# A change to a kernel

A Trainium2 kernel in Tile. Each change is traced through the code before it is run; then its result is given, and at the end why.

## The inputs

From the reference program:

~~~python
D_MODEL = 1024
BATCH = 1
SEQ = 1024
DEPTH = 1
CHUNK = 64
EPS = 1e-6
CONV_CH = D_MODEL
CONV_WIDTH = 31
SGU_CH = D_MODEL
SGU_GROUPS = 8
SGU_GROUP_CH = SGU_CH // SGU_GROUPS
SGU_BLOCK = 128
IN_WIDTH = 2 * CONV_CH + 2 * SGU_CH + 2 * D_MODEL
PEER_HEADS = 8
PEER_N_KEYS = 128
PEER_N_EXPERTS = PEER_N_KEYS * PEER_N_KEYS
PEER_TOPK = 16
PEER_D_KEY = 256
PEER_D_HALF = PEER_D_KEY // 2
PEER_TOKEN_BLOCK = 128
kernel_name = "hybrid_conv_sgu_peer_adaln_block"
_drawn_inputs = setup_inputs
def setup_inputs(seed: int = 0) -> dict:
    key = jax.random.key(seed)
    ks = jax.random.split(key, 24)
    f32 = jnp.float32
    L, D = DEPTH, D_MODEL
    def nrm(k, shape, scale):
        return jax.random.normal(k, shape, f32) * scale
    return {
        "x": nrm(ks[0], (BATCH, SEQ, D), 1.0),
        "c": nrm(ks[1], (BATCH, D), 1.0),
        "w_ada": nrm(ks[2], (L, D, 6 * D), 0.5 * D ** -0.5),
        "b_ada": nrm(ks[3], (L, 6 * D), 0.01),
        "g_norm1": 1.0 + nrm(ks[4], (L, D), 0.02),
        "w_in": nrm(ks[5], (L, D, IN_WIDTH), D ** -0.5),
        "conv_dw_w": nrm(ks[6], (L, CONV_WIDTH, CONV_CH), CONV_WIDTH ** -0.5),
        "conv_dw_b": nrm(ks[7], (L, CONV_CH), 0.01),
        "conv_ln_g": 1.0 + nrm(ks[8], (L, CONV_CH), 0.02),
        "conv_ln_b": nrm(ks[9], (L, CONV_CH), 0.01),
        "w_conv_out": nrm(ks[10], (L, CONV_CH, D), CONV_CH ** -0.5),
        "sgu_ln_g": 1.0 + nrm(ks[11], (L, SGU_CH), 0.02),
        "sgu_ln_b": nrm(ks[12], (L, SGU_CH), 0.01),
        "w_spatial": nrm(ks[13], (L, SGU_GROUPS, SGU_BLOCK, SGU_BLOCK), SGU_BLOCK ** -0.5),
        "b_spatial": 1.0 + nrm(ks[14], (L, SGU_GROUPS, SGU_BLOCK), 0.02),
        "w_sgu_out": nrm(ks[15], (L, SGU_CH, D), SGU_CH ** -0.5),
        "w_out": nrm(ks[16], (L, D, D), D ** -0.5),
        "g_norm2": 1.0 + nrm(ks[17], (L, D), 0.02),
        "w_query": nrm(ks[18], (L, D, PEER_HEADS * PEER_D_KEY), D ** -0.5),
        "sub_keys": nrm(ks[19], (L, PEER_HEADS, 2, PEER_N_KEYS, PEER_D_HALF), PEER_D_HALF ** -0.5),
        "expert_u": nrm(ks[20], (L, PEER_N_EXPERTS, D), D ** -0.5),
        "expert_v": nrm(ks[21], (L, PEER_N_EXPERTS, D), 1.0),
        "g_final": 1.0 + nrm(ks[22], (D,), 0.02),
    }
def setup_inputs(seed=0):
    import zlib
    import numpy as np
    out = dict(_drawn_inputs(seed))
    spreads = {}
    factors = {'g_norm1': 3.98,
     'conv_dw_b': 64.0,
     'conv_ln_g': 200.0,
     'conv_ln_b': 200.0,
     'sgu_ln_g': 99.017,
     'sgu_ln_b': 200.0,
     'b_spatial': 85.835,
     'g_final': 22.046,
     'g_norm2': 46.895}
    for name, (base, spread) in spreads.items():
        noise = np.random.default_rng([zlib.crc32(name.encode()), seed]).standard_normal(out[name].shape)
        drawn = base * np.exp(spread * noise) if base else spread * noise
        out[name] = jnp.asarray(drawn.astype(out[name].dtype))
    for name, factor in factors.items():
        out[name] = (out[name] * factor).astype(out[name].dtype)
    return out
~~~

## The kernel

This version passes the check below. Parts that the changes do not touch are left out, as marked.

~~~python
from contextlib import ExitStack
import concourse.bass as bass
import concourse.tile as tile
from concourse import mybir
from concourse.masks import make_identity
F32 = mybir.dt.float32
F32R = mybir.dt.float32r
BF16 = mybir.dt.bfloat16
I32 = mybir.dt.int32
U32 = mybir.dt.uint32
AF = mybir.ActivationFunctionType
OP = mybir.AluOpType
AX = mybir.AxisListType
P = 128
D = 1024
J = D // P
T = 1024
EPS = 1e-6
CW = 31
H = 8
K = 16
NEG = -3.0e38
NDT = 5
NA = T // P - NDT
NB = NDT * P
PIECE = NB // 2
BLOCKS = [(0,3),(3,2),(5,3)]
TC = 32
NCH = NB // TC
NST = 6
NRAW = 2
NSO = 2
NPG = 3
SACT = 0.7
NTK = 4
GI = 4
PATTERN = "rpprp" * 2
PRE = 4
RG = 160
RP = 1
NK = 6
NGB = 6
NZ = 4
LEAD = 1.0
DLEAD = 0.3
WSLACK = 7.0
ASLACK = 3.0
DSLACK = 1.0
DLAG = 1.0
def size(ap):
    n = 1
    for s in ap.shape[1:]:
        n *= s
    return n
class Plan:
    LAT = {"pe": 0.62, "dve": 0.15, "act": 0.16, "pool": 0.08, "dma": 0.9}
    def __init__(self, nc):
        self.nc = nc
        self.t = {"pe": 0.0, "dve": 0.0, "act": 0.0, "pool": 0.0, "dma": 0.0, "sp": 0.0}
        self.regs, self.rings = {}, {}
        self.bg, self.tasks, self.epoch = [], [], 0
        self.table = 0
        self.lead = LEAD
        self.late = False
    @property
    def now(self):
        return self.t["pe"]
    def _rec(self, ap):
# ... lines 69 to 83 left out
    def _span(ap):
        dims = list(ap.ap)
        if ap.tensor.shape[0] == P and dims[0][0] >= 1 and len(dims) > 1:
            dims = dims[1:]
            lo = ap.offset % max(1, ap.ap[0][0])
        else:
            lo = ap.offset
        return lo, lo + sum((c - 1) * s for s, c in dims) + 1
    def ready(self, ap, eng=None, write=False):
        base, w, r = self._rec(ap)
        lo, hi = self._span(ap)
        t = base
        for d in ((w, r) if write else (w,)):
            for (a, b, e), x in d.items():
                if x > t and a < hi and lo < b and not (e == eng and (write or e == "pe")):
                    t = x
        return t
    def op(self, eng, cost, outs, ins):
        t = self.t[eng]
        who = "dma" if eng == "sp" else eng
        for ap in ins:
            t = max(t, self.ready(ap, eng))
        for ap in outs:
            t = max(t, self.ready(ap, who, True))
        self.t[eng] = end = t + cost
        if eng == "sp":
            self.t["dma"] = end = max(end + 0.65, self.t["dma"]) + self.xfer
            eng = "dma"
        x = end + self.LAT[eng]
        for ap in ins:
            r = self._rec(ap)[2]
            r[self._span(ap) + (eng,)] = x
        for ap in outs:
            _, w, r = self._rec(ap)
            lo, hi = self._span(ap)
            for d in (w, r):
                for k in [k for k in d if lo <= k[0] and k[1] <= hi]:
                    del d[k]
            w[(lo, hi, eng)] = x
        return x
    def mm(self, ps, w, x, start, stop):
        n = size(x)
        self.nc.tensor.matmul(ps, w, x, start=start, stop=stop)
        if w.dtype == F32:
            c = max(n / 600, 0.213)
        elif w.dtype == BF16:
            c = max(n, 64) / 2400 + 0.0025
        else:
            c = max(n, 256) / 2400 + 0.0025
        return self.op("pe", c, [ps], [w, x])
    def tr(self, ps, x, ident):
        self.nc.tensor.transpose(ps, x, ident)
        return self.op("pe", 0.11, [ps], [x])
    def _v(self, outs, ins, n, f=1.0):
        return self.op("dve", (n * f + 66) / 960, outs, ins)
    def tt(self, out, a, b, op, f=1.0):
        self.nc.vector.tensor_tensor(out=out, in0=a, in1=b, op=op)
        return self._v([out], [a, b], size(out), f)
    def ts(self, out, a, s1, s2, op0, op1=None, f=0.5):
        if op1 is None:
            self.nc.vector.tensor_scalar(out, a, s1, s2, op0=op0)
        else:
            self.nc.vector.tensor_scalar(out, a, s1, s2, op0=op0, op1=op1)
        aps = [s for s in (s1, s2) if hasattr(s, "tensor")]
        return self.op("dve", (size(out) * f + 66) / 960 + 0.061 * len(aps), [out], [a] + aps)
    def stt(self, out, a, s, b, op0, op1, accum_out=None):
        kw = {} if accum_out is None else {"accum_out": accum_out}
        self.nc.vector.scalar_tensor_tensor(out, a, s, b, op0=op0, op1=op1, **kw)
        aps = [s] if hasattr(s, "tensor") else []
        return self.op("dve", (size(out) + 66) / 960 + 0.061 * len(aps), [out] + list(kw.values()), [a, b] + aps)
    def vcopy(self, out, a):
        self.nc.vector.tensor_copy(out, a)
        return self._v([out], [a], size(out), 0.5)
    def recip(self, x):
        self.nc.vector.reciprocal(x, x)
        return self._v([x], [x], size(x) * 4)
    def reduce(self, out, x, axis=AX.X):
        self.nc.vector.tensor_reduce(out=out, in_=x, op=OP.add, axis=axis)
        return self._v([out], [x], size(x))
    def act(self, out, a, func, accum_out=None, **kw):
        aps = [kw[k] for k in ("bias", "scale") if hasattr(kw.get(k), "tensor")]
        if accum_out is not None:
            self.nc.scalar.activation(out, a, func, accum_out=accum_out, **kw)
        else:
            self.nc.scalar.activation(out, a, func, **kw)
        sets = {AF.Sqrt: 1, AF.Sigmoid: 2, AF.Silu: 3, AF.Gelu_apprx_tanh: 4, AF.Exp: 5}
        load = sets.get(func, self.table) != self.table
        self.table = sets.get(func, self.table)
        return self.op("act", (size(out) + 112) / 1200 + 0.093 * len(aps) + 1.3 * load,
                       [out] + ([] if accum_out is None else [accum_out]), [a] + aps)
    def acopy(self, out, a):
        self.nc.scalar.copy(out, a)
        return self.op("act", (size(out) + 112) / 1200, [out], [a])
    def ew(self, out, a, b, op, slack=0.0):
        n = size(out)
        r = max(self.ready(x) for x in (a, b))
        r = max(r, self.ready(out, None, True))
        v = max(self.t["dve"], r) + n / 960
        g = max(self.t["pool"], r) + n * 2.25e-3
        if g < max(v, self.now + slack):
            self.nc.gpsimd.tensor_tensor(out=out, in0=a, in1=b, op=op)
            return self.op("pool", 0.13 + n * 2.13e-3, [out], [a, b])
        return self.tt(out, a, b, op)
    def sub(self, out, a, b, slack=0.0):
        return self.ew(out, a, b, OP.subtract, slack)
    def split(self, hi, lo, x, slack=0.0):
        yield self.ready(x)
        yield self.acopy(hi, x)
        yield self.sub(lo, x, hi.bitcast(F32), slack)
    def gathered(self, out, idx):
        t = self.op("pool", 1.04, [out], [idx])
        self.t["dma"] = max(t + 0.6, self.t["dma"]) + 1.456
        w = self._rec(out)[1]
        for k in w:
            w[k] = self.t["dma"] + self.LAT["dma"]
    def store(self, out, src):
        if not self.late:
            return self.load(out, src)
        self.nc.gpsimd.dma_start(out, src)
        x = self.op("pool", 1.0, [], [src])
        self.t["dma"] = x = max(x + 0.65, self.t["dma"]) + size(src) * 4 * src.shape[0] / 360e3
        self._rec(src)[2][self._span(src) + ("dma",)] = x + self.LAT["dma"]
        self._rec(out)[1][self._span(out) + ("dma",)] = x + self.LAT["dma"]
    def load(self, out, src):
        self.nc.sync.dma_start(out, src)
        self.xfer = size(out) * 4 * out.shape[0] / 360e3
        ok = lambda x: hasattr(x.tensor, "tag_meta")
        return self.op("sp", 0.45, [out] if ok(out) else [], [src] if ok(src) else [])
    def add(self, gen, urgent=False, free=False):
        g = [gen, 0.0, False, -1 if free else 0 if urgent else 1]
        self.bg.append(g)
        return g
    def task(self, gen):
        g = [gen, 0.0, True, self.epoch]
        self.tasks.append(g)
        self.step(g)
        return g
    def step(self, g):
        if not self.alive(g) or g[0].gi_running:
            return
        r = next(g[0], "end")
        if r == "end":
            (self.tasks if g[2] else self.bg).remove(g)
        else:
            g[1] = r or 0.0
# ... lines 229 to 245 left out
    def alive(self, g):
        return g in (self.tasks if g[2] else self.bg)
    def drain(self, gs, also=()):
        while any(self.alive(g) for g in gs):
            for g in sorted((g for g in (*gs, *also) if self.alive(g)), key=lambda g: g[1]):
                self.step(g)
                for x in list(self.tasks):
                    if x[1] <= self.t["dve"] and self.alive(x):
                        self.step(x)
    def flush(self, age=0):
        self.drain([g for g in self.tasks if g[3] <= self.epoch - age and g[3] >= 0])
def build(ctx, tc, I, O):
    nc = tc.nc
    out = O["out"]
    pl = Plan(nc)
    ctx.enter_context(tc.manual_schedule())
    dram = ctx.enter_context(tc.tile_pool(name="dram", bufs=1, space=bass.MemoryType.DRAM))
    rows_d = dram.tile([4, D], F32, name="rows_d")
    h1_d = dram.tile([T, D], F32, name="h1_d")
    n2_d = dram.tile([T - NB, D], F32, name="n2_d")
    n2t_d = dram.tile([P, J, NB], F32, name="n2t_d")
    sc_d = dram.tile([T, 16 * P], F32, name="sc_d")
    g_d = dram.tile([NCH, P, P * TC], F32, name="g_d")
    e_d = dram.tile([NA, P, P], I32, name="e_d")
    ga_d = dram.tile([NA, P, P], F32, name="ga_d")
    cst = ctx.enter_context(tc.tile_pool(name="cst", bufs=1))
    ident = cst.tile([P, P], F32, name="ident")
    make_identity(nc, ident)
    eps = cst.tile([P, 1], F32, name="eps")
    nc.vector.memset(eps, EPS)
    io16 = cst.tile([P, K, K], BF16, name="io16")
    nc.gpsimd.iota(io16, pattern=[[1, K], [0, K]], base=0, channel_multiplier=0,
                   allow_small_or_imprecise_dtypes=True)
    iorep = cst.tile([P, P, NTK], BF16, name="iorep")
# ... lines 280 to 282 left out
    def route(rp, t, dst):
        vals = rp.tile([P, H, 2, K], F32, name="vals", tag="vals")
        idx = rp.tile([P, H, 2, K], U32, name="idx", tag="idx")
# ... lines 286 to 299 left out
        def fetch(q):
            while (t, q) not in stored:
                yield pl.now + 1.0
            sc = rp.tile([P, 4, P], F32, name="sc", tag="sc", bufs=2)
            pl.load(sc, sc_d[t * P:(t + 1) * P, q * 512:(q + 1) * 512].rearrange("t (a b) -> t a b", a=4))
            scs.append(sc)
# ... lines 306 to 316 left out
        idb = rp.tile([P, H, 2, K], BF16, name="idb", tag="idb")
        pl.vcopy(idb, idx)
        cand = rp.tile([P, H, 64], F32, name="cand", tag="sc", bufs=2)
        s1, s2 = vals[:, :, 0, :], vals[:, :, 1, :]
# ... lines 321 to 326 left out
        s = rp.tile([P, H, K], F32, name="s", tag="s")
        pos = rp.tile([P, H, K], U32, name="pos", tag="pos")
# ... lines 329 to 332 left out
        ta = rp.tile([P, H, K], U32, name="ta", tag="ta")
        tb = rp.tile([P, H, K], U32, name="tb", tag="tb")
        r1 = rp.tile([P, H, K], F32, name="r1", tag="r1")
        r2 = rp.tile([P, H, K], F32, name="r2", tag="r2")
# ... lines 337 to 341 left out
        t2 = rp.tile([P, H, K], F32, name="t2", tag="ta")
# ... lines 343 to 349 left out
        for p, r, o in ((0, r1, i1f), (1, r2, i2f)):
            rb = rp.tile([P, H, K], BF16, name="rb", tag="tb")
            pl.vcopy(rb, r)
            shp = [P, H // 2, K, K]
            for q in range(2):
                hs = slice(q * H // 2, (q + 1) * H // 2)
                oh = rp.tile(shp, BF16, name="oh", tag="sc", bufs=2)
# ... lines 357 to 364 left out
        m = rp.tile([P, H], F32, name="m", tag="m")
# ... lines 366 to 370 left out
        z = rp.tile([P, H], F32, name="z", tag="zs")
# ... lines 372 to 374 left out
    class Scatter:
        NQ = P // NTK
        def __init__(self, sb, psp):
            self.sb, self.psp = sb, psp
            self.routed, self.tiles, self.pgs, self.evacd = [], [], {}, 0
            self.so, self.made = [], 0
            self.gens = [pl.add(self.prepare(), free=True), pl.add(self.produce()),
                         pl.add(self.multiply(), free=True), pl.add(self.evacuate(), free=True)]
        def prepare(self):
            for t in range(NDT):
# ... lines 385 to 388 left out
                gT = self.sb.tile([P, P], F32, name="gT", tag="gT")
                iB = self.sb.tile([P, 2, P], BF16, name="iB", tag="iB")
                gB = self.sb.tile([P, 3, P], BF16, name="gB", tag="gB")
                pg = self.psp.tile([P, 512], F32, name="pg", tag="pg")
# ... lines 393 to 401 left out
        def onehots(self, n):
            gB, iB = self.tiles[0]
            q = n % self.NQ
            sl = slice(q * NTK, (q + 1) * NTK)
            o1 = self.sb.tile([P, P, NTK], BF16, name="o1", tag="o1", bufs=2)
            o2 = self.sb.tile([P, P, NTK], BF16, name="o2", tag="o2", bufs=3)
            yield max([pl.ready(x, None, True) for x in (o1, o2)] + [pl.ready(iB), pl.ready(gB)])
            for a, o in enumerate((o1, o2)):
                pl.tt(o, iorep, iB[:, a, sl].unsqueeze(1).to_broadcast([P, P, NTK]), OP.is_equal, 0.5)
            return o1, o2, gB[:, :, sl]
        def scaled(self, o1, o2, g):
            so = self.sb.tile([P, 3, P, NTK], BF16, name="so", tag="so", bufs=NSO)
            yield max(pl.ready(o1), pl.ready(so, None, True))
            shp = [P, 3, P, NTK]
            pl.tt(so, o1.unsqueeze(1).to_broadcast(shp), g.unsqueeze(2).to_broadcast(shp), OP.mult, 0.5)
            return o2, so
# ... lines 418 to 434 left out
        def multiply(self):
            for n in range(NDT * self.NQ):
                while not self.so or n - self.evacd > NPG - 1:
                    yield pl.now + 0.1
                o2, so = self.so.pop(0)
                pg = self.psp.tile([P, 512], F32, name="pg", tag="pg").rearrange("p (t i) -> p t i", t=NTK)
                yield max(pl.ready(so), pl.ready(pg, None, True))
                for v in range(NTK):
                    for a in range(3):
                        pl.mm(pg[:, v, :], o2[:, :, v], so[:, a, :, v], a == 0, a == 2)
                self.pgs[n] = pg
        def evacuate(self):
            nq = TC // NTK
            for n in range(NDT * self.NQ):
                ch, q = divmod(n, nq)
                if q == 0:
                    sts = [self.sb.tile([P, P // 4, TC], F32, name="st", tag="st", bufs=NST) for _ in range(4)]
# ... lines 452 to 464 left out
    rp = ctx.enter_context(tc.tile_pool(name="rp", bufs=1))
    fctx = ExitStack()
    ap1 = fctx.enter_context(tc.tile_pool(name="ap1", bufs=1))
    ap = fctx.enter_context(tc.tile_pool(name="ap", bufs=1))
    fc = fctx.enter_context(tc.tile_pool(name="fc", bufs=1))
    wp = fctx.enter_context(tc.tile_pool(name="wp", bufs=2))
    tp = fctx.enter_context(tc.tile_pool(name="tp", bufs=4))
    sctx = ExitStack()
    gsb = sctx.enter_context(tc.tile_pool(name="gsb", bufs=1, side="right"))
    psp = fctx.enter_context(tc.tile_pool(name="psp", bufs=8 - NPG, space=bass.MemoryType.PSUM))
    pgp = sctx.enter_context(tc.tile_pool(name="pgp", bufs=NPG, side="right", space=bass.MemoryType.PSUM))
    def psum():
        return psp.tile([P, 512], F32, name="ps", tag="ps")
    def cload(name, shape):
        t_ = fc.tile(shape, F32, name=name)
        pl.load(t_, I[name])
        return t_
    def flat(w):
        return w.rearrange("p j c -> p (j c)")
    def weights():
        def w_v():
            for cb in range(2):
                for jq in range(4):
                    yield flat(I["w_v"][cb, jq])
# ... lines 489 to 514 left out
    def fetch_w():
        src = next(wsrc, None)
        if src is not None:
            raws.append(wp.tile([P, D], F32, name="raw", tag="raw", bufs=2))
            pl.load(raws[-1], src)
    def split_w():
        if raws:
            hi = wp.tile([P, D], F32R, name="whi", tag="whi", bufs=3)
            lo = wp.tile([P, D], F32R, name="wlo", tag="wlo", bufs=3)
            raw = raws.pop(0)
            def work():
                yield from pl.split(hi, lo, raw, WSLACK)
                fetch_w()
            ahead.append((hi, lo, pl.task(work())))
            ahead[-1][2][3] = -1
    def next_w():
        hi, lo, g = ahead.pop(0)
        pl.drain([g])
        split_w()
        return hi, lo
    def mm3(ps, wh, wl, xh, xl, first, last):
        pl.mm(ps, wh, xh, first, False)
        pl.mm(ps, wh, xl, False, False)
        pl.mm(ps, wl, xh, False, last)
    ada_todo = []
    def product(xh, xl, N):
        wh, wl = next_w()
        pl.epoch += 1
        pl.flush(2)
        ps = psum()
        for j in range(J):
            js = slice(j * P, (j + 1) * P)
            mm3(ps[:, :N], wh[:, js], wl[:, js], xh[:, j, :N], xl[:, j, :N], j == 0, j == J - 1)
            pl.tick()
        return ps
    def products_t(xh, xl, nt):
        for cb in range(2):
            pv = [psum() for _ in range(nt)]
# ... lines 553 to 565 left out
    ones = fc.tile([P, P], F32, name="ones")
    nc.vector.memset(ones, 1.0)
    pl.act(cT, cT, AF.Silu)
    mcol = fc.tile([P, 4, J], F32, name="mcol")
    def ada(ch):
        which, half = divmod(ch, 2)
        acc = tp.tile([P, 512], F32, name="acc", tag="acc", bufs=3)
        row = tp.tile([P, 512], F32, name="row", tag="acc", bufs=3)
        pl.load(row, I["b_ada"][ch:ch + 1, :].partition_broadcast(P))
        hs = slice(half * 512, (half + 1) * 512)
        raw = []
        def fetch(jq):
            if jq < 4:
                raw.append(gsb.tile([P, 2, 512], F32, name="aw", tag="st", bufs=NST))
                pl.load(raw[jq], I["w_ada"][ch, jq])
# ... lines 581 to 606 left out
        if which == 4:
            pl.load(acc, I["g2"][half:half + 1, :].partition_broadcast(P))
            yield pl.ready(acc)
            yield pl.stt(acc, row, 1.0, acc, OP.add, OP.mult)
            pl.load(rows_d[2:3, hs], acc[0:1, :])
        else:
            r = {2: 0, 5: 1, 3: 3}[which]
            pl.load(rows_d[r:r + 1, hs], row[0:1, :])
    def to_T(xn, hi, lo, sl, ca, cb, spill=None):
        nf = tp.tile([P, J, P], F32, name="nf", tag="t4k", bufs=2)
        yield pl.ready(xn)
        for b in range(2):
            pt = psum()
            for a in range(4):
                j = b * 4 + a
                pl.tr(pt[:, a * P:(a + 1) * P], xn[:, j * P:(j + 1) * P], ident)
            for a in range(4):
                j = b * 4 + a
                src = pt[:, a * P:(a + 1) * P]
                if pl.t["dve"] + DLAG < pl.t["act"]:
                    pl.ts(nf[:, j, :], src, mcol[:, ca, j:j + 1], mcol[:, cb, j:j + 1], OP.mult, OP.add, 1.0)
                else:
                    pl.act(nf[:, j, :], src, AF.Identity, bias=mcol[:, cb, j:j + 1], scale=mcol[:, ca, j:j + 1])
            js = slice(b * 4, b * 4 + 4)
            f = pl.acopy(hi[:, js, sl], nf[:, js, :])
        yield f
        if spill is not None:
            pl.load(spill, nf)
        f = pl.sub(lo[:, :, sl], nf, hi[:, :, sl].bitcast(F32), 2.0)
        yield f
    def norm_tile(x, o):
        yield pl.ready(x)
        sq = tp.tile([P, D], BF16, name="sq", tag="so", bufs=2)
        ss = tp.tile([P, 1], F32, name="ss", tag="ss")
        yield pl.act(sq, x, AF.Square, accum_out=ss)
        r = tp.tile([P, 1], F32, name="rstd", tag="rstd", bufs=4)
        yield pl.act(r, ss, AF.Sqrt, bias=eps, scale=1.0 / D)
        yield pl.recip(r)
        yield pl.act(o, x, AF.Copy, scale=r)
    def mix_tables(j):
        w = tp.tile([P, P], F32, name="ws", tag="ws", bufs=2)
        pl.load(w, I["ws"][j])
        def mask():
            yield pl.ready(w)
            nc.vector.memset(w[64:128, 0:64], 0.0)
            pl._v([w], [], 64, 0.5)
        pl.task(mask())
        t_ = tp.tile([P, P], F32, name="tg", tag="tg", bufs=2)
        pl.load(t_, I["bs"][j:j + 1, :].partition_broadcast(P))
        return w, t_
    NM = max(n for _, n in BLOCKS) * P
    def big(tag, dt=F32):
        pool = ap if tag[1] in "hl" else ap1
        return pool.tile([P, J, NM], dt, name=tag, tag=tag)
    def small(name="ts"):
        return tp.tile([P, NM], F32, name=name, tag="ts", bufs=5)
    pairs = [("nh", "nl"), ("gh", "gl")]
    def pair(k):
        return [big(n, F32R) for n in pairs[k % 2]]
    def norm_in(t0, nt, k, res):
        xn = ap1.tile([P, NM // P, D], F32, name="xn", tag="act")
        xs = []
        def fetch(t):
            if t < nt:
                xs.append(tp.tile([P, D], F32, name="x", tag="t4k", bufs=2))
                pl.load(xs[t], I["x"][(t0 + t) * P:(t0 + t + 1) * P, :])
        fetch(0)
        fetch(1)
        for t in range(nt):
            yield from norm_tile(xs[t], xn[:, t, :])
            fetch(t + 2)
        while pieces:
            yield pl.now + 0.5
        res.extend(pair(k))
        for t in range(nt):
            yield from to_T(xn[:, t, :], *res, slice(t * P, (t + 1) * P), 1, 0)
    def v_of(nh, nl, nt):
        v = ap1.tile([P, NM // P, D], F32, name="v", tag="act")
# ... lines 685 to 687 left out
        def norm(t):
            st = tp.tile([P, 2, 6], F32, name="bst", tag="bst")
# ... lines 690 to 694 left out
            mv = tp.tile([P, 2], F32, name="mv", tag="mv")
            nc.vector.bn_aggr(out=mv, in_=st)
            yield pl._v([mv], [st], 12)
            r = tp.tile([P, 1], F32, name="rstd", tag="rstd", bufs=4)
# ... lines 699 to 704 left out
    def conv(zc, zs, done, N, free, res, k):
        for j in range(J):
# ... lines 707 to 710 left out
            odd = tp.tile([P, NM], F32, name="odd", tag="odd", bufs=1)
# ... lines 712 to 719 left out
            pl.ew(accs[0], accs[0], accs[1], OP.add, ASLACK)
            done.append(j)
        yield pl.ready(zc[:, J - 1, :N])
        ps = psum()
        for j in range(J):
# ... lines 725 to 742 left out
        rz = small()
        yield pl.act(rz[:, :N], pq[:, :N], AF.Sqrt, bias=eps)
        pl.recip(rz[:, :N])
        for j in range(J):
            pl.ew(zc[:, j, :N], zc[:, j, :N], rz[:, :N], OP.mult, ASLACK)
            pl.act(zc[:, j, :N], zc[:, j, :N], AF.Silu, bias=cols[:, 3, j:j + 1], scale=cols[:, 2, j:j + 1])
            yield
        while not free:
            yield pl.now + 1.0
        res.extend(pair(k))
        for j in range(J):
            yield from pl.split(res[0][:, j, :N], res[1][:, j, :N], zc[:, j, :N], ASLACK)
    class Conv:
        def __init__(self, b, nn):
            self.N, self.nn = BLOCKS[b][1] * P, nn
            self.zs, self.done, self.free, self.out = {}, [], [], []
            self.zc = big("zc")
            self.gen = pl.add(conv(self.zc, self.zs, self.done, self.N, self.free, self.out, b + 1), True)
        def glu(self, j):
            N = self.N
# ... lines 763 to 766 left out
            def rest():
                yield max(pl.ready(sg), pl.ready(pv))
                while len(self.done) < j - NZ + 1:
                    pl.step(self.gen)
                z = tp.tile([P, CW - 1 + NM], F32, name="z", tag="z", bufs=NZ)
                pl.vcopy(z[:, :CW - 1], ztail[:, j, :])
                pl.tt(z[:, CW - 1:CW - 1 + N], pv[:, :N], sg[:, :N], OP.mult)
                pl.vcopy(ztail[:, j, :], z[:, N:N + CW - 1])
                self.zs[j] = z
            pl.task(rest())
    def front(b, nn, v, cv):
        t0, nt = BLOCKS[b]
        nxt = BLOCKS[b + 1] if b + 1 < len(BLOCKS) else None
        N = nt * P
        nh, nl = nn
        tk = lambda t: slice((t0 + t) * P, (t0 + t + 1) * P)
        gh, gl = pair(b + 1)
        pend = []
        def mix(j, pu, ws, tg):
            ps = psum()
            pm, pt = ps[:, :N], ps[:, 512 - P:]
            for t in range(nt):
                pl.mm(pm[:, t * P:(t + 1) * P], v[:, t, j * P:(j + 1) * P], ws, True, True)
            pl.mm(pt, ones, ws, True, True)
            pl.task(mixed(j, pu, pm, pt, tg))
        def mixed(j, pu, pm, pt, tg):
            yield max(pl.ready(pt), pl.ready(tg))
            pl.stt(tg, pt, cols[:, 5, j:j + 1], tg, OP.mult, OP.add)
            mx = small()
            pl.stt(mx[:, :N].rearrange("p (a b) -> p a b", a=nt), pm.rearrange("p (a b) -> p a b", a=nt),
                   cols[:, 4, j:j + 1], tg.unsqueeze(1).to_broadcast([P, nt, P]), OP.mult, OP.add)
            pl.tt(mx[:, :N], mx[:, :N], pu[:, :N], OP.mult)
            yield from pl.split(gh[:, j, :N], gl[:, j, :N], mx[:, :N], ASLACK)
        if b == 0:
# ... lines 801 to 812 left out
        mg = big("act")
        def merge(m, py, sg):
            yield max(pl.ready(py), pl.ready(sg))
            pl.tt(mg[:, m, :N], py[:, :N], sg[:, :N], OP.mult)
# ... lines 817 to 832 left out
        mh, ml = pair(b)
        def merge2(m, py):
            sg = small()
            yield pl.ready(py)
            pl.tt(sg[:, :N], py[:, :N], sga[:, m, :N], OP.mult)
            pl.ew(mg[:, m, :N], mg[:, m, :N], sg[:, :N], OP.add, ASLACK)
            yield from pl.split(mh[:, m, :N], ml[:, m, :N], mg[:, m, :N], ASLACK)
# ... lines 840 to 848 left out
        h1 = ap1.tile([P, NM // P, D], F32, name="h1", tag="zc")
# ... lines 850 to 852 left out
        def gate1(cb):
            g1s.append(tp.tile([P, 512], F32, name="g1r", tag="acc", bufs=3))
            pl.load(g1s[cb], rows_d[0:1, cb * 512:(cb + 1) * 512].partition_broadcast(P))
        gate1(0)
        def residual(t, cb, po):
            hs = slice(cb * 512, (cb + 1) * 512)
            tmp = tp.tile([P, 512], F32, name="tmpo", tag="so", bufs=2)
            yield pl.ready(po)
            pl.tt(tmp, po, g1s[cb], OP.mult)
            if t + 1 == nt and cb == 0:
                gate1(1)
            pl.ew(h1[:, t, hs], h1[:, t, hs], tmp, OP.add, ASLACK)
        def n2_T(t):
            yield pl.ready(h1[:, t, :])
            pl.load(h1_d[tk(t), :], h1[:, t, :])
            yield from norm_tile(h1[:, t, :], xn[:, t, :])
            pl.drain(ada_todo[:2])
            yield from to_T(xn[:, t, :], n2h, n2l, slice(t * P, (t + 1) * P), 3, 2,
                            n2t_d[:, :, tk(t)] if t0 + t < NDT else None)
        def n2_rows(t):
            a2 = tp.tile([P, D], F32, name="a2", tag="t4k", bufs=2)
            pl.load(a2, rows_d[2:3, :].partition_broadcast(P))
            yield max(pl.ready(a2), pl.ready(xn[:, t, :]))
            f = pl.ew(a2, xn[:, t, :], a2, OP.mult, ASLACK)
            s2 = tp.tile([P, D], F32, name="s2", tag="t4k", bufs=2)
            pl.load(s2, rows_d[3:4, :].partition_broadcast(P))
            yield max(f, pl.ready(s2))
            yield pl.ew(a2, a2, s2, OP.add, ASLACK)
            r = (t0 + t - NDT) * P
            pl.load(n2_d[r:r + P, :], a2)
        def rows():
            for t in range(max(0, NDT - t0), nt):
                yield from n2_rows(t)
        for cb, po in products_t(mh, ml, nt):
            for t in range(nt):
                pl.task(residual(t, cb, po[t]))
        pl.flush()
        n2h, n2l = pair(b)
        xn = big("sga").rearrange("p j n -> p (j n)").rearrange("p (t d) -> p t d", d=D)
# ... lines 892 to 904 left out
        def scores(q4, a, qT, sk):
# ... lines 906 to 908 left out
            def store():
                yield pl.ready(ps)
                so = tp.tile([P, NM // P, P], F32, name="so", tag="so", bufs=2)
                yield pl.acopy(so[:, :nt, :], ps[:, :N].rearrange("p (t k) -> p t k", t=nt))
                c = (4 * q4 + a) * P
                pl.store(sc_d[t0 * P:(t0 + nt) * P, c:c + P].rearrange("(t p) k -> p t k", p=P), so[:, :nt, :])
                if a == 3:
                    stored.update((t0 + t, q4) for t in range(nt))
            pl.task(store())
        for q4 in range(4):
            sk = tp.tile([P, 4, P], F32, name="sk", tag="acc", bufs=3)
# ... lines 920 to 929 left out
        pl.late = not nxt
        scores(*last.pop())
        pl.flush()
        pl.late = False
# ... lines 934 to 936 left out
    onesd = fc.tile([P, P], F32, name="onesd")
    nc.vector.memset(onesd, 1.0 / D)
    ztail = fc.tile([P, J, CW - 1], F32, name="ztail")
# ... lines 940 to 958 left out
    for ch in range(4):
        acc = tp.tile([P, 512], F32, name="acc", tag="acc", bufs=3)
# ... lines 961 to 972 left out
        row = tp.tile([P, 512], F32, name="row", tag="acc", bufs=3)
# ... lines 974 to 982 left out
    def rest_of_ada(i, chs):
        while any(pl.alive(g) for g in ada_todo[:i]):
            yield pl.now + 1.0
        for ch in chs:
            yield from ada(ch)
# ... lines 988 to 990 left out
    def routes():
        for t in range(NDT):
            while len(sct.routed) > 1:
                yield pl.now + 1.0
            r = [rp.tile([P, P], F32, name=n, tag=n, bufs=2) for n in ("gate", "i1f", "i2f")]
            yield from route(rp, t, r)
            sct.routed.append(r)
        for a in range(NA):
# ... lines 999 to 1002 left out
            r = [rp.tile([P, P], F32, name=n, tag=n, bufs=2) for n in ("gate", "i1f", "i2f")]
            yield from route(rp, NDT + a, r)
            e = rp.tile([P, P], I32, name="e", tag="s")
# ... lines 1006 to 1015 left out
    pl.lead = DLEAD
    def final(pool, tmp, sq, y, t):
        g2 = tmp()
        pl.load(g2, rows_d[1:2, :].partition_broadcast(P))
        yield pl.ready(g2)
        pl.tt(y, y, g2, OP.mult)
        h = tmp()
        pl.load(h, h1_d[t * P:(t + 1) * P, :])
        yield from final2(pool, sq, y, h, None, t, tmp)
    def final2(pool, sq, y, h, gf, t, tmp=None):
# ... lines 1026 to 1030 left out
        ss = pool.tile([P, 1], F32, name="fss", tag="fss", bufs=4)
        yield f
        yield pl.act(sq(), y, AF.Square, accum_out=ss)
        r = pool.tile([P, 1], F32, name="rstd", tag="rstd", bufs=4)
        yield pl.act(r, ss, AF.Sqrt, bias=eps, scale=1.0 / D)
# ... lines 1036 to 1040 left out
    dq1 = dctx.enter_context(tc.tile_pool(name="dq1", bufs=1))
    dq = dctx.enter_context(tc.tile_pool(name="dq", bufs=1))
    dp = dctx.enter_context(tc.tile_pool(name="dp", bufs=1))
    pa = dctx.enter_context(tc.tile_pool(name="pa", bufs=1, space=bass.MemoryType.PSUM))
    pr = dctx.enter_context(tc.tile_pool(name="pr", bufs=8 - 1 - NK, space=bass.MemoryType.PSUM))
    def row_order():
        for i in range(P + 1):
            if i < P:
                yield "u", i
            if i:
                yield "v", i - 1
    class Rows:
        def __init__(self):
            self.order = row_order()
            self.raw, self.two, self.queue = {}, {}, []
            self.fetch()
        def fetch(self):
            k = next(self.order, None)
            if k is not None:
                self.raw[k] = dq1.tile([P, D], F32, name="raw", tag="raw", bufs=NRAW)
                x, i = k
                pl.load(self.raw[k], flat(I["uT"][i]) if x == "u" else I["v"][i * P:(i + 1) * P, :])
        def split(self, x, i):
            if i >= P:
                return
            nb = 2 if x == "u" else 4
            hi = (dq1 if x == "u" else dp).tile([P, D], F32R, name=x + "h", tag=x + "h", bufs=nb)
            lo = (dq if x == "u" else dp).tile([P, D], F32R, name=x + "l", tag=x + "l", bufs=nb)
            while (x, i) not in self.raw:
                pl.drain([self.two[self.queue[0][1]][2]])
            raw = self.raw.pop((x, i))
            e = [False, (x, i)]
            self.queue.append(e)
            def work():
                yield from pl.split(hi, lo, raw, DSLACK)
                e[0] = True
                while self.queue and self.queue[0][0]:
                    self.queue.pop(0)
                    self.fetch()
            self.two[x, i] = hi, lo, pl.task(work())
        def get(self, x, i):
            hi, lo, g = self.two[x, i]
            pl.drain([g])
            return hi, lo
    def load_g(q):
        gts = []
        for hf in range(2):
            gt = dp.tile([P, NCH // 2, GI * TC], F32, name="gt", tag="gt", bufs=4)
            pl.load(gt, g_d[hf * NCH // 2:(hf + 1) * NCH // 2, :, q * GI * TC:(q + 1) * GI * TC]
                    .rearrange("c p x -> p c x"))
            gts.append(gt)
        return gts
    def gathers():
        keep = dctx.enter_context(tc.tile_pool(name="keep", bufs=1))
        ra = [(keep.tile([P, P], I32, name=f"e{a}"), keep.tile([P, P], F32, name=f"ga{a}"),
               keep.tile([P, P], F32, name=f"aa{a}")) for a in range(NA)]
        ga = dctx.enter_context(tc.tile_pool(name="ga", bufs=1))
# ... lines 1098 to 1100 left out
        def finish(y, a):
            yield from final(ga, tmp, sq, y, NDT + a)
            ended.add(a)
# ... lines 1104 to 1123 left out
        def issue():
            n = len(order) - 1
            a, ph, k = order[n]
            w = ga.tile([P, D], F32, name="w", tag="w", bufs=NGB)
            nc.gpsimd.indirect_dma_start(out=w, out_offset=None, in_=I["v" if ph else "u"],
                                         in_offset=bass.IndirectOffsetOnAxis(ap=ra[a][0][:, k:k + 1], axis=0))
            pl.gathered(w, ra[a][0])
            rows[n] = w
        def tmp():
            if len(order) < 2 * NA * P:
                return ga.tile([P, D], F32, name="ft", tag="ft")
            return ga.tile([P, D], F32, name="ft", tag="w", bufs=NGB)
        def sq():
            return ga.tile([P, D], BF16, name="scr", tag="scr")
        n2 = ya = None
        for n in range(2 * NA * P):
# ... lines 1140 to 1149 left out
            if ph == 0 and k == 0:
                n2 = ga.tile([P, D], F32, name="n2", tag="n2")
# ... lines 1152 to 1156 left out
            elif k == 0:
                ya = ga.tile([P, D], F32, name="ya", tag="n2" if a == NA - 1 else "ya")
# ... lines 1159 to 1168 left out
    gs, nfs = [], []
    for j in range(J):
        tag = ("hh", "hl")[j % 2]
        nfs.append(dq1.tile([P, NB], F32, name="nfr", tag=tag, bufs=4))
    rows_ = Rows()
    rows_.split("u", 0)
    n2h = dq.tile([P, J, NB], F32R, name="n2h", tag="n2h")
    n2l = dq.tile([P, J, NB], F32R, name="n2l", tag="n2l")
# ... lines 1177 to 1186 left out
    NR = len(units) - NK
    yb = dp.tile([P, NR, 512], F32, name="yb")
    pkeep = []
    def scattered():
        pl.drain(sct.gens, [rg])
        sctx.close()
        pk = dctx.enter_context(tc.tile_pool(name="pk", bufs=1, space=bass.MemoryType.PSUM))
        pkeep.extend(pk.tile([P, 512], F32, name=f"pk{i}") for i in range(NK))
        pl.step(pl.add(gathers(), True))
        g_all[0][:] = load_g(0)
        g_all[1][:] = load_g(1)
# ... lines 1198 to 1203 left out
    def u_piece(s, b, uh, ul, ge=None):
# ... lines 1205 to 1207 left out
        if n < 2 * PRE and n % 2:
            pp = pr.tile([P, 512], F32, name="pr", tag="pr")
        else:
            pp = pa.tile([P, 512], F32, name="pa", tag="pa")
        gts = g_all[s // GI]
        bs = slice(b * PIECE, (b + 1) * PIECE)
# ... lines 1214 to 1217 left out
        hh, hl, ts_ = hs_[s]
# ... lines 1219 to 1221 left out
        if ge is None:
            ge = dp.tile([P, PIECE], F32, name="ge", tag="ge", bufs=3)
        def gated():
            yield pl.ready(pp)
            f = pl.act(ge, pp[:, :PIECE], AF.Gelu_apprx_tanh)
            out_of.append(1)
            while gts[b] is None:
                yield max(pl.now, pl.t["dve"]) + 0.3
            yield max(f, pl.ready(gts[b]))
            gv = ge.rearrange("p (c t) -> p c t", t=TC)
            pl.tt(gv, gv, gts[b][:, :, (s % GI) * TC:(s % GI + 1) * TC], OP.mult)
            yield from pl.split(hh[:, bs], hl[:, bs], ge, 4.0)
            gating.remove(g)
# ... lines 1235 to 1238 left out
    def u_row(s):
        hs_[s] = (dq1.tile([P, NB], F32R, name="hh", tag="hh", bufs=4),
                  dq1.tile([P, NB], F32R, name="hl", tag="hl", bufs=4), [])
        return rows_.get("u", s)
    def add_y(x, ps, first):
        yield pl.ready(ps)
        if first:
            pl.vcopy(yb[:, x, :], ps)
        else:
            pl.tt(yb[:, x, :], yb[:, x, :], ps, OP.add)
    def v_unit(pr_, x):
        t, dh = units[x]
        sl, ds_ = slice(t * P, (t + 1) * P), slice(dh * 512, (dh + 1) * 512)
        if x < NR:
            while len(adds) > 8 - 2 - NK:
                pl.drain([adds.pop(0)])
            ps = pr.tile([P, 512], F32, name="pr", tag="pr")
# ... lines 1256 to 1272 left out
    def final_loads():
        for k, src in (("g2", rows_d[1:2, :]), ("gf", I["gf"][0:1, :])):
            last[k] = dq1.tile([P, D], F32, name=k, tag="raw", bufs=NRAW)
            pl.load(last[k], src.partition_broadcast(P))
        last["y"] = dq.tile([P, NDT, D], F32, name="yf", tag="n2h")
        last["h"] = dq.tile([P, NDT, D], F32, name="hf", tag="n2l")
        for t in range(NDT):
            pl.load(last["h"][:, t, :], h1_d[t * P:(t + 1) * P, :])
    def end(t, gs):
        while any(pl.alive(g) for g in gs):
            yield pl.now + 0.1
        y = last["y"][:, t, :]
        xs = [x for x in range(len(units)) if units[x][0] == t]
        srcs = [pkeep[x - NR] if x >= NR else yb[:, x, :] for x in xs]
        yield max(pl.ready(a) for a in srcs + [last["g2"]])
        for x, a in zip(xs, srcs):
            ds_ = slice(units[x][1] * 512, (units[x][1] + 1) * 512)
            pl.tt(y[:, ds_], a, last["g2"][:, ds_], OP.mult)
        yield from final2(dp, lambda: dq1.tile([P, D], BF16, name="fsq", tag="hl", bufs=4), y,
                          last["h"][:, t, :], last["gf"], t)
    def first_rows():
        ges = [None, None]
        for _ in range(2):
            x = dp.tile([P, D], F32, name="gex", tag="vl", bufs=4)
# ... lines 1297 to 1334 left out
        for b, xs in enumerate((vu[:cut], vu[cut:])):
# ... lines 1336 to 1347 left out
    def mt(w):
        return w.reshape(J, P, w.shape[1] // P, P).transpose(2, 1, 0, 3)
    def rt(w):
        return w.reshape(4, 2, P, w.shape[1] // 512, 512).transpose(3, 0, 2, 1, 4)
    def col(x):
        return x.reshape(J, P).T
# ... lines 1354 to 1378 left out
def kernel(**inputs):
    import concourse.bacc as bacc
    from concourse.bass_utils import run_bass_kernel_spmd
    nc = bacc.Bacc("TRN2", target_bir_lowering=False, num_devices=1)
    arrays = layout(inputs)
    aps = {k: nc.dram_tensor(f"in_{k}", a.shape, mybir.dt.from_np(a.dtype), kind="ExternalInput").ap()
           for k, a in arrays.items()}
    o = nc.dram_tensor("out_0", (T, D), F32, kind="ExternalOutput").ap()
    with tile.TileContext(nc) as tc, ExitStack() as ctx:
        build(ctx, tc, aps, {"out": o})
    r = run_bass_kernel_spmd(nc, [{f"in_{k}": a for k, a in arrays.items()}], core_ids=[0])
    return r.results[0]["out_0"].reshape(1, T, D)
~~~

## The check

Each version is built for the chip and then run in the instruction-level simulator with its race detector on. The run must end, and the outputs must be finite and agree with the reference within bounds. A version can fail by a data race, a semaphore race, a deadlock, NaN or inf, wrong values, a read of memory that it has not written, or a refusal by the build. The simulator fills memory that was never written with NaN and refuses most reads of bytes that still belong to an earlier tile. Tile gives a tile its slot at its first write; tiles of one tag take their slots in the order in which the code first writes them, while other ready work may be reordered; a deadlock over slots is found when the kernel is built.

## Change 1, to the kernel above

~~~diff
--- before.py
+++ after.py
@@ -31,7 +31,6 @@
 NRAW = 2
 NSO = 2
 NPG = 3
-SACT = 0.7
 NTK = 4
 GI = 4
 PATTERN = "rpprp" * 2
@@ -43,9 +42,6 @@
 NZ = 4
 LEAD = 1.0
 DLEAD = 0.3
-WSLACK = 7.0
-ASLACK = 3.0
-DSLACK = 1.0
 DLAG = 1.0
 def size(ap):
     n = 1
@@ -135,7 +131,7 @@
         self.nc.tensor.transpose(ps, x, ident)
         return self.op("pe", 0.11, [ps], [x])
     def _v(self, outs, ins, n, f=1.0):
-        return self.op("dve", (n * f + 66) / 960, outs, ins)
+        return self.op("dve", (n * f + 139) / 960, outs, ins)
     def tt(self, out, a, b, op, f=1.0):
         self.nc.vector.tensor_tensor(out=out, in0=a, in1=b, op=op)
         return self._v([out], [a, b], size(out), f)
@@ -145,12 +141,12 @@
         else:
             self.nc.vector.tensor_scalar(out, a, s1, s2, op0=op0, op1=op1)
         aps = [s for s in (s1, s2) if hasattr(s, "tensor")]
-        return self.op("dve", (size(out) * f + 66) / 960 + 0.061 * len(aps), [out], [a] + aps)
+        return self.op("dve", (size(out) * f + 139) / 960 + 0.061 * len(aps), [out], [a] + aps)
     def stt(self, out, a, s, b, op0, op1, accum_out=None):
         kw = {} if accum_out is None else {"accum_out": accum_out}
         self.nc.vector.scalar_tensor_tensor(out, a, s, b, op0=op0, op1=op1, **kw)
         aps = [s] if hasattr(s, "tensor") else []
-        return self.op("dve", (size(out) + 66) / 960 + 0.061 * len(aps), [out] + list(kw.values()), [a, b] + aps)
+        return self.op("dve", (size(out) + 139) / 960 + 0.061 * len(aps), [out] + list(kw.values()), [a, b] + aps)
     def vcopy(self, out, a):
         self.nc.vector.tensor_copy(out, a)
         return self._v([out], [a], size(out), 0.5)
@@ -174,22 +170,14 @@
     def acopy(self, out, a):
         self.nc.scalar.copy(out, a)
         return self.op("act", (size(out) + 112) / 1200, [out], [a])
-    def ew(self, out, a, b, op, slack=0.0):
-        n = size(out)
-        r = max(self.ready(x) for x in (a, b))
-        r = max(r, self.ready(out, None, True))
-        v = max(self.t["dve"], r) + n / 960
-        g = max(self.t["pool"], r) + n * 2.25e-3
-        if g < max(v, self.now + slack):
-            self.nc.gpsimd.tensor_tensor(out=out, in0=a, in1=b, op=op)
-            return self.op("pool", 0.13 + n * 2.13e-3, [out], [a, b])
+    def ew(self, out, a, b, op):
         return self.tt(out, a, b, op)
-    def sub(self, out, a, b, slack=0.0):
-        return self.ew(out, a, b, OP.subtract, slack)
-    def split(self, hi, lo, x, slack=0.0):
+    def sub(self, out, a, b):
+        return self.tt(out, a, b, OP.subtract)
+    def split(self, hi, lo, x):
         yield self.ready(x)
         yield self.acopy(hi, x)
-        yield self.sub(lo, x, hi.bitcast(F32), slack)
+        yield self.sub(lo, x, hi.bitcast(F32))
     def gathered(self, out, idx):
         t = self.op("pool", 1.04, [out], [idx])
         self.t["dma"] = max(t + 0.6, self.t["dma"]) + 1.456
@@ -247,11 +235,16 @@
         return g in (self.tasks if g[2] else self.bg)
     def drain(self, gs, also=()):
         while any(self.alive(g) for g in gs):
+            before = dict(self.t)
             for g in sorted((g for g in (*gs, *also) if self.alive(g)), key=lambda g: g[1]):
                 self.step(g)
                 for x in list(self.tasks):
                     if x[1] <= self.t["dve"] and self.alive(x):
                         self.step(x)
+            if before == self.t:
+                rest = [x for x in self.tasks if x not in gs and not x[0].gi_running]
+                if rest:
+                    self.step(min(rest, key=lambda g: g[1]))
     def flush(self, age=0):
         self.drain([g for g in self.tasks if g[3] <= self.epoch - age and g[3] >= 0])
 def build(ctx, tc, I, O):
@@ -523,7 +516,7 @@
             lo = wp.tile([P, D], F32R, name="wlo", tag="wlo", bufs=3)
             raw = raws.pop(0)
             def work():
-                yield from pl.split(hi, lo, raw, WSLACK)
+                yield from pl.split(hi, lo, raw)
                 fetch_w()
             ahead.append((hi, lo, pl.task(work())))
             ahead[-1][2][3] = -1
@@ -612,7 +605,11 @@
         else:
             r = {2: 0, 5: 1, 3: 3}[which]
             pl.load(rows_d[r:r + 1, hs], row[0:1, :])
+    held = []
     def to_T(xn, hi, lo, sl, ca, cb, spill=None):
+        while len(held) > 1:
+            yield max(pl.now, pl.t["dve"]) + 0.1
+        held.append(1)
         nf = tp.tile([P, J, P], F32, name="nf", tag="t4k", bufs=2)
         yield pl.ready(xn)
         for b in range(2):
@@ -632,7 +629,8 @@
         yield f
         if spill is not None:
             pl.load(spill, nf)
-        f = pl.sub(lo[:, :, sl], nf, hi[:, :, sl].bitcast(F32), 2.0)
+        f = pl.sub(lo[:, :, sl], nf, hi[:, :, sl].bitcast(F32))
+        held.pop()
         yield f
     def norm_tile(x, o):
         yield pl.ready(x)
@@ -665,18 +663,13 @@
         return [big(n, F32R) for n in pairs[k % 2]]
     def norm_in(t0, nt, k, res):
         xn = ap1.tile([P, NM // P, D], F32, name="xn", tag="act")
-        xs = []
-        def fetch(t):
-            if t < nt:
-                xs.append(tp.tile([P, D], F32, name="x", tag="t4k", bufs=2))
-                pl.load(xs[t], I["x"][(t0 + t) * P:(t0 + t + 1) * P, :])
-        fetch(0)
-        fetch(1)
         for t in range(nt):
-            yield from norm_tile(xs[t], xn[:, t, :])
-            fetch(t + 2)
+            pl.load(xn[:, t, :], I["x"][(t0 + t) * P:(t0 + t + 1) * P, :])
+        yield
+        for t in range(nt):
+            yield from norm_tile(xn[:, t, :], xn[:, t, :])
         while pieces:
-            yield pl.now + 0.5
+            yield max(pl.now, pl.t["dve"]) + 0.5
         res.extend(pair(k))
         for t in range(nt):
             yield from to_T(xn[:, t, :], *res, slice(t * P, (t + 1) * P), 1, 0)
@@ -717,7 +710,7 @@
                 pl.stt(acc, z[:, i:i + N], cw[:, j, i:i + 1], acc, OP.mult, OP.add)
                 if i % 2 == 0:
                     yield
-            pl.ew(accs[0], accs[0], accs[1], OP.add, ASLACK)
+            pl.ew(accs[0], accs[0], accs[1], OP.add)
             done.append(j)
         yield pl.ready(zc[:, J - 1, :N])
         ps = psum()
@@ -744,14 +737,14 @@
         yield pl.act(rz[:, :N], pq[:, :N], AF.Sqrt, bias=eps)
         pl.recip(rz[:, :N])
         for j in range(J):
-            pl.ew(zc[:, j, :N], zc[:, j, :N], rz[:, :N], OP.mult, ASLACK)
+            pl.ew(zc[:, j, :N], zc[:, j, :N], rz[:, :N], OP.mult)
             pl.act(zc[:, j, :N], zc[:, j, :N], AF.Silu, bias=cols[:, 3, j:j + 1], scale=cols[:, 2, j:j + 1])
             yield
         while not free:
             yield pl.now + 1.0
         res.extend(pair(k))
         for j in range(J):
-            yield from pl.split(res[0][:, j, :N], res[1][:, j, :N], zc[:, j, :N], ASLACK)
+            yield from pl.split(res[0][:, j, :N], res[1][:, j, :N], zc[:, j, :N])
     class Conv:
         def __init__(self, b, nn):
             self.N, self.nn = BLOCKS[b][1] * P, nn
@@ -796,7 +789,7 @@
             pl.stt(mx[:, :N].rearrange("p (a b) -> p a b", a=nt), pm.rearrange("p (a b) -> p a b", a=nt),
                    cols[:, 4, j:j + 1], tg.unsqueeze(1).to_broadcast([P, nt, P]), OP.mult, OP.add)
             pl.tt(mx[:, :N], mx[:, :N], pu[:, :N], OP.mult)
-            yield from pl.split(gh[:, j, :N], gl[:, j, :N], mx[:, :N], ASLACK)
+            yield from pl.split(gh[:, j, :N], gl[:, j, :N], mx[:, :N])
         if b == 0:
             cv = Conv(b, nn)
         for j in range(J):
@@ -835,8 +828,8 @@
             sg = small()
             yield pl.ready(py)
             pl.tt(sg[:, :N], py[:, :N], sga[:, m, :N], OP.mult)
-            pl.ew(mg[:, m, :N], mg[:, m, :N], sg[:, :N], OP.add, ASLACK)
-            yield from pl.split(mh[:, m, :N], ml[:, m, :N], mg[:, m, :N], ASLACK)
+            pl.ew(mg[:, m, :N], mg[:, m, :N], sg[:, :N], OP.add)
+            yield from pl.split(mh[:, m, :N], ml[:, m, :N], mg[:, m, :N])
         for m in range(J):
             py = product(yh, yl, N)
             pl.task(merge2(m, py))
@@ -861,7 +854,7 @@
             pl.tt(tmp, po, g1s[cb], OP.mult)
             if t + 1 == nt and cb == 0:
                 gate1(1)
-            pl.ew(h1[:, t, hs], h1[:, t, hs], tmp, OP.add, ASLACK)
+            pl.ew(h1[:, t, hs], h1[:, t, hs], tmp, OP.add)
         def n2_T(t):
             yield pl.ready(h1[:, t, :])
             pl.load(h1_d[tk(t), :], h1[:, t, :])
@@ -870,16 +863,20 @@
             yield from to_T(xn[:, t, :], n2h, n2l, slice(t * P, (t + 1) * P), 3, 2,
                             n2t_d[:, :, tk(t)] if t0 + t < NDT else None)
         def n2_rows(t):
+            while held:
+                yield max(pl.now, pl.t["dve"]) + 0.1
+            held.extend((1, 1))
             a2 = tp.tile([P, D], F32, name="a2", tag="t4k", bufs=2)
             pl.load(a2, rows_d[2:3, :].partition_broadcast(P))
             yield max(pl.ready(a2), pl.ready(xn[:, t, :]))
-            f = pl.ew(a2, xn[:, t, :], a2, OP.mult, ASLACK)
+            f = pl.ew(a2, xn[:, t, :], a2, OP.mult)
             s2 = tp.tile([P, D], F32, name="s2", tag="t4k", bufs=2)
             pl.load(s2, rows_d[3:4, :].partition_broadcast(P))
             yield max(f, pl.ready(s2))
-            yield pl.ew(a2, a2, s2, OP.add, ASLACK)
+            yield pl.ew(a2, a2, s2, OP.add)
             r = (t0 + t - NDT) * P
             pl.load(n2_d[r:r + P, :], a2)
+            held.clear()
         def rows():
             for t in range(max(0, NDT - t0), nt):
                 yield from n2_rows(t)
@@ -1072,7 +1069,7 @@
             e = [False, (x, i)]
             self.queue.append(e)
             def work():
-                yield from pl.split(hi, lo, raw, DSLACK)
+                yield from pl.split(hi, lo, raw)
                 e[0] = True
                 while self.queue and self.queue[0][0]:
                     self.queue.pop(0)
@@ -1230,7 +1227,7 @@
             yield max(f, pl.ready(gts[b]))
             gv = ge.rearrange("p (c t) -> p c t", t=TC)
             pl.tt(gv, gv, gts[b][:, :, (s % GI) * TC:(s % GI + 1) * TC], OP.mult)
-            yield from pl.split(hh[:, bs], hl[:, bs], ge, 4.0)
+            yield from pl.split(hh[:, bs], hl[:, bs], ge)
             gating.remove(g)
         g = pl.task(gated())
         gating.append(g)
@@ -1280,7 +1277,7 @@
             pl.load(last["h"][:, t, :], h1_d[t * P:(t + 1) * P, :])
     def end(t, gs):
         while any(pl.alive(g) for g in gs):
-            yield pl.now + 0.1
+            yield max(pl.now, pl.t["dve"]) + 0.1
         y = last["y"][:, t, :]
         xs = [x for x in range(len(units)) if units[x][0] == t]
         srcs = [pkeep[x - NR] if x >= NR else yb[:, x, :] for x in xs]
~~~

### Trace

1. The hunks, in order.
- Constants `SACT`, `WSLACK`, `ASLACK`, `DSLACK` are deleted.
- `_v`, `ts`, `stt`: the modelled DVE fixed cost goes from 66 to 139. No instruction changes, only emission order.
- `ew`, `sub`, `split`: the GpSimd branch and `slack` go; every such op becomes `nc.vector.tensor_tensor`.
- `drain`: steps one outside task when no clock moved.
- `split_w`: argument dropped.
- `to_T`: new list `held` guards tag `t4k` (`bufs=2`); `held.pop()` follows the `sub`.
- `norm_in`: x is loaded straight into `xn` (tag `act`) and normalised in place; the `t4k` tiles `x` go.
- `conv`, `mixed`, `merge2`, `residual`: arguments dropped.
- `n2_rows`: takes both `held` places, ends with `held.clear()`.
- `Rows.split`, `gated`: arguments dropped.
- `end`: the poll time follows the DVE clock.

2. Is a deleted name still used? Every printed use of `WSLACK`, `ASLACK` and `DSLACK` is edited, as are the literals `2.0` and `4.0`. `SACT` has no printed use, and no hunk removes one. `evacuate`, `produce`, `final2` and `gathers` are partly left out, so a remaining use of `SACT` or of a fifth `ew` argument is not visible. The printed lines show none.

3. Are the moved operands legal on VectorE? `pl.sub(lo, x, hi.bitcast(F32))` has an F32R output and two SBUF inputs from partition 0. The old `ew` ended in `return self.tt(out, a, b, op)` with those same operands, so both engines were possible targets. All operands of the printed `ew` calls (`zc`, `odd`, `rz`, `mg`, `sg`, `h1`, `tmp`, `a2`, `s2`, `xn`) come from `tp`, `ap` or `ap1`, all SBUF, all 128 partitions, so none of these ops has two PSUM inputs and none has inputs in different quadrants. The removed branch held no explicit wait; Tile derives each from the accesses. New DVE neighbours such as `pl.tt(tmp, po, g1s[cb], OP.mult)` followed by `pl.ew(h1, h1, tmp, OP.add)` are a same-engine read after write. The Trainium skill, "VectorE: DVE Perf Modes", says the drain does not make this safe and a semaphore does; the dependency is on the tracked tile `tmp`, so Tile supplies it.

4. In-place norm. `xn` is `[128, 3, 1024]` fp32, 12 KiB per partition, unchanged. For block 0 the loads fill t = 0, 1, 2 from rows 0..383; block 1 fills t = 0, 1 from rows 384..639; block 2 fills t = 0..2 from rows 640..1023. `norm_tile` reads `x` in `pl.act(sq, x, AF.Square, accum_out=ss)`, then writes `pl.act(o, x, AF.Copy, scale=r)` over exactly the same range. That write depends on `r`, which depends on `ss`, so the squaring has read x before it is overwritten. `to_T` runs for `t in range(nt)` only, so the unloaded third slice of block 1 is never read. Values are as before.

5. Does the earlier first write of `xn` close a slot cycle? Tag `act` lives in `ap1` with `bufs=1` and is shared by `xn`, `v` and `mg = big("act")`. Before, the first write was the ScalarE copy after two yields on `ready`; now it is an SP DMA at the generator's first step. If the previous `act` tile (`mg`) still had readers to be emitted that needed a later SP load or another `act` tile, the load would wait for ever. The last readers of `mg` are the `pl.split(mh, ml, mg...)` in `merge2`. The `tile()` call for `xn` stands at the same first step as before. The line that starts `norm_in` for the next block is left out. The printed lines show no load that `merge2`'s split needs, so no cycle can be drawn from them; the question stays partly open.

6. `held` run by hand, block 2 (t0 = 5, nt = 3, `rows()` covers t = 0..2). Three `n2_T` each reach `to_T`. The first appends (length 1), the second appends (length 2), the third polls at `while len(held) > 1`. The first emits its `sub`, the last reader of its `nf`, and pops; the third then allocates. So at most two `nf` tiles have unemitted readers, matching `bufs=2`. `n2_rows` polls until `held` is empty, sets length 2, takes `a2` and `s2`, and clears after `pl.load(n2_d[r:r + P, :], a2)`, the last reader of `a2`; r = 0, 128, 256 of 384 rows. Can `held.pop()` meet an empty list? Test and append have no yield between them, `n2_rows` enters only at length 0, and no `to_T` enters at length 2, so no `to_T` is inside when `clear()` runs. With `x` gone, the printed `t4k` users are `nf`, `a2` and `s2`, all guarded.

7. Can the polls spin for ever while tracing? A holder of `held` never polls on `held`; it yields only ready times. In `n2_T`, `pl.drain(ada_todo[:2])` comes before `to_T`, so that generator itself holds nothing during it. In `drain`, a listed generator is stepped each round whatever its time, and tasks are stepped once `x[1] <= self.t["dve"]`. If a holder is an outside task whose time lies beyond the DVE clock, `before == self.t` holds and `self.step(min(rest, ...))` advances it. A polling task in `rest` could be the minimum repeatedly, since its time is clock + 0.1, and starve a holder with a later time; that needs two pollers in different sets. A holder in `bg` is not in `rest` at all. How `n2_T`, `rows` and `norm_in` are launched, and `tick`, are left out, so neither case can be followed to a hang.

8. Does the changed cost model reorder other rings badly? Unguarded tags include `ts` (5), `so` (2), `acc` (3), `ps` (5 banks) and `ge` (3). In `residual`, `tmp` (tag `so`) is allocated before `yield pl.ready(po)`, but slots go at first write, and the write and its only read are emitted with no yield between them. `g1s[1]` is appended by the task t = nt−1, cb = 0; a cb = 1 task resuming earlier would fail on the index, but its `po` comes from later matmuls. `mixed` and `merge2` hold a `ts` tile across yields; `pl.flush(2)` in `product` finishes tasks two epochs old, which bounds them by count rather than by time. The new fallback in `drain` steps tasks ahead of their modelled time, which moves emission. `Rows.fetch` and `fetch_w` still follow the end of `split`, so raw slots are reloaded after their last reader.

9. Space does not grow: no tile is added and `t4k` keeps its 4 KiB size.

10. Weighing. No fault is certain from the printed lines. The possible ones, in order met: a leftover name in unprinted code, an endless poll while tracing, then a slot cycle on `act` or another ring under the new emission order; the last two would show as a deadlock. The riskiest new access is the DMA and in-place write into `xn`; its value is closed by `scale=r` on the copy, and the `t4k` ring by `held.pop()` after the `sub`. The version is expected to pass, with a deadlock as the main alternative.

Verdict before the run: it passes the check (chance of passing: 66 in 100).

### Result

The version passed the check. It also gave the right result on a Trainium2 chip.

## Why change 1 passed

A near version deadlocked:

~~~text
DeadlockException: Deadlock detected!
Tile nf_3420 (needed by I-3467, InstTensorScalarPtr from kernel.py::142) is waiting for a slot of tag 't4k' of pool 'tp' (bufs=2); all of that tag's slots are held by nf_3419, nf_3441.
If the tiles on a line above must be live at the same time, raise bufs= for their tag or give some of them another tag.
  line 1370, in kernel: with tile.TileContext(nc) as tc, ExitStack() as ctx:
~~~

From that version to this one:

~~~diff
--- before.py
+++ after.py
@@ -236,4 +236,5 @@
     def drain(self, gs, also=()):
         while any(self.alive(g) for g in gs):
+            before = dict(self.t)
             for g in sorted((g for g in (*gs, *also) if self.alive(g)), key=lambda g: g[1]):
                 self.step(g)
@@ -241,4 +242,8 @@
                     if x[1] <= self.t["dve"] and self.alive(x):
                         self.step(x)
+            if before == self.t:
+                rest = [x for x in self.tasks if x not in gs and not x[0].gi_running]
+                if rest:
+                    self.step(min(rest, key=lambda g: g[1]))
     def flush(self, age=0):
         self.drain([g for g in self.tasks if g[3] <= self.epoch - age and g[3] >= 0])
@@ -601,5 +606,9 @@
             r = {2: 0, 5: 1, 3: 3}[which]
             pl.load(rows_d[r:r + 1, hs], row[0:1, :])
+    held = []
     def to_T(xn, hi, lo, sl, ca, cb, spill=None):
+        while len(held) > 1:
+            yield max(pl.now, pl.t["dve"]) + 0.1
+        held.append(1)
         nf = tp.tile([P, J, P], F32, name="nf", tag="t4k", bufs=2)
         yield pl.ready(xn)
@@ -622,4 +631,5 @@
             pl.load(spill, nf)
         f = pl.sub(lo[:, :, sl], nf, hi[:, :, sl].bitcast(F32))
+        held.pop()
         yield f
     def norm_tile(x, o):
@@ -854,4 +864,7 @@
                             n2t_d[:, :, tk(t)] if t0 + t < NDT else None)
         def n2_rows(t):
+            while held:
+                yield max(pl.now, pl.t["dve"]) + 0.1
+            held.extend((1, 1))
             a2 = tp.tile([P, D], F32, name="a2", tag="t4k", bufs=2)
             pl.load(a2, rows_d[2:3, :].partition_broadcast(P))
@@ -864,4 +877,5 @@
             r = (t0 + t - NDT) * P
             pl.load(n2_d[r:r + P, :], a2)
+            held.clear()
         def rows():
             for t in range(max(0, NDT - t0), nt):
~~~

The easiest place to break was tag `t4k` of pool `tp`, `bufs=2`. Each `to_T` takes an `nf` tile of that tag and keeps it across yields until `pl.sub(lo[:, :, sl], nf, hi[:, :, sl].bitcast(F32))`, its last reader. The deciding rule is in the message: a tile waits for a slot while both are held, and a cycle over slots stops the build. Without the guard three `nf` tiles were interleaved: `nf_3420` waited at an `InstTensorScalarPtr` while `nf_3419` and `nf_3441` held both slots. That instruction is likely the `pl.ts(nf[:, j, :], src, mcol[:, ca, j:j + 1], ...)` on VectorE, and the holders' `sub`, now always on VectorE, likely stood behind it; the message does not name those readers.

This version admits a `to_T` only past `while len(held) > 1` and frees the place with `held.pop()` after the `sub`, so a third `nf` is first written only after an earlier one's last reader is emitted. `n2_rows` takes both places for `a2` and `s2`. The other differing lines, in `drain`, step one outside task when no clock moved, likely so that a poll on `held` does not stall a drain; the run does not test them apart from the guard. The kernel before the change had no guard; it was likely spared by its emission order under the old costs and by the GpSimd branch of `ew` (not run separately). The chip run, apart from the simulator, also gave the right result.

The trace in hindsight. The following details were false, none of them decisive. Step 1 says of the new DVE costs "No instruction changes, only emission order", but `to_T` chooses between `pl.ts` and `pl.act` by `if pl.t["dve"] + DLAG < pl.t["act"]`, so the modelled clocks also choose the engine, and the instruction that waited in the near version is likely from that branch. Step 5 puts the old first write of `xn` "after two yields on `ready`", but `norm_tile` yields four times before that copy, and only the first yield is on `ready`. Step 8 says that `merge2` holds a `ts` tile across yields, but its `sg` is first written after `yield pl.ready(py)` and last read by the `pl.ew` with no yield between; only `mixed` does so. Step 10 says that an endless poll would show as a deadlock, but it would keep the tracing from ending, before any slot is given. Step 6 decided it: "at most two `nf` tiles have unemitted readers, matching `bufs=2`", the very cycle the near version hit; its r = 0, 128, 256 of 384 rows recounts. The pass settles, for this schedule, step 2 (no leftover `SACT` or extra argument was reached), step 5 (no cycle on `act`), step 7 (no endless poll) and step 8 (the unguarded rings). Steps 2, 5 and 7 rested on left-out lines and said so. Step 8's bound by `pl.flush(2)` and its `g1s[1]` ordering rested on left-out lines, those of `products_t` and `tick` among them.

To carry over. When a change alters the emission order of interleaved generators or moves a tile's last reader onto the engine of its first writer, count for each tag how many tiles can be written before the last reader of an earlier one is emitted, and compare that with `bufs`.
